# A change to a kernel

A Trainium2 kernel in raw Bass. Each change is traced through the code before it is run; then its result is given, and at the end why.

## The inputs

From the reference program:

~~~python
D_MODEL = 2048
BATCH = 1
SEQ = 256
DEPTH = 2
CHUNK = 64
HEAD_DIM = 128
N_MIX_HEADS = D_MODEL // HEAD_DIM
SB_HEADS = N_MIX_HEADS // 4
GDN_HEADS = N_MIX_HEADS // 2
SWA_HEADS = N_MIX_HEADS // 4
SWA_KV_HEADS = SWA_HEADS // 2
SB_BLOCK = 128
GDN_CONV = 4
SWA_WINDOW = 128
ROPE_THETA = 10000.0
D_FF = ((8 * D_MODEL // 3 + 255) // 256) * 256
FFN_CONV = 3
EPS = 1e-6
SB_WIDTH = SB_HEADS * HEAD_DIM
GDN_WIDTH = GDN_HEADS * HEAD_DIM
SWA_WIDTH = SWA_HEADS * HEAD_DIM
SWA_KV_WIDTH = SWA_KV_HEADS * HEAD_DIM
MIX_WIDTH = SB_WIDTH + GDN_WIDTH + SWA_WIDTH
IN_SIZES = [SB_WIDTH, SB_WIDTH, SB_WIDTH, 3 * GDN_WIDTH, GDN_WIDTH, GDN_HEADS, GDN_HEADS,
            SWA_WIDTH, SWA_KV_WIDTH, SWA_KV_WIDTH]
IN_WIDTH = int(sum(IN_SIZES))
IN_SPLIT_POINTS = [int(v) for v in np.cumsum(IN_SIZES)[:-1]]
kernel_name = "hybrid_sb_gdn_swa_convffn"
_drawn_inputs = setup_inputs
def setup_inputs(seed: int = 0) -> dict:
    key = jax.random.key(seed)
    ks = jax.random.split(key, 16)
    def normal(k, shape, scale):
        return jax.random.normal(k, shape, jnp.float32) * scale
    dt = jnp.exp(jax.random.uniform(ks[5], (DEPTH, GDN_HEADS), jnp.float32,
                                    minval=math.log(1e-3), maxval=math.log(1e-1)))
    return {
        "x": normal(ks[0], (BATCH, SEQ, D_MODEL), 1.0),
        "attn_norm": 1.0 + normal(ks[1], (DEPTH, D_MODEL), 0.02),
        "w_in": normal(ks[2], (DEPTH, D_MODEL, IN_WIDTH), D_MODEL ** -0.5),
        "gdn_conv": normal(ks[3], (DEPTH, GDN_CONV, 3 * GDN_WIDTH), GDN_CONV ** -0.5),
        "gdn_a_log": jnp.log(jax.random.uniform(ks[4], (DEPTH, GDN_HEADS), jnp.float32, minval=1.0, maxval=16.0)),
        "gdn_dt_bias": dt + jnp.log(-jnp.expm1(-dt)),
        "gdn_norm": 1.0 + normal(ks[6], (DEPTH, HEAD_DIM), 0.02),
        "swa_sinks": normal(ks[7], (DEPTH, SWA_HEADS), 1.0),
        "w_o": normal(ks[8], (DEPTH, MIX_WIDTH, D_MODEL), MIX_WIDTH ** -0.5),
        "ffn_norm": 1.0 + normal(ks[9], (DEPTH, D_MODEL), 0.02),
        "w_up": normal(ks[10], (DEPTH, D_MODEL, 2 * D_FF), D_MODEL ** -0.5),
        "ffn_conv": normal(ks[11], (DEPTH, FFN_CONV, D_FF), FFN_CONV ** -0.5),
        "ffn_conv_bias": normal(ks[12], (DEPTH, D_FF), 0.02),
        "w_down": normal(ks[13], (DEPTH, D_FF, D_MODEL), D_FF ** -0.5),
        "final_norm": 1.0 + normal(ks[14], (D_MODEL,), 0.02),
    }
def setup_inputs(seed=0):
    import zlib
    import numpy as np
    out = dict(_drawn_inputs(seed))
    spreads = {}
    factors = {'gdn_norm': 4.617,
     'swa_sinks': 64.0,
     'ffn_norm': 2.83,
     'ffn_conv_bias': 4.217,
     'final_norm': 7.764}
    for name, (base, spread) in spreads.items():
        noise = np.random.default_rng([zlib.crc32(name.encode()), seed]).standard_normal(out[name].shape)
        drawn = base * np.exp(spread * noise) if base else spread * noise
        out[name] = __import__('jax').numpy.asarray(drawn.astype(out[name].dtype))
    for name, factor in factors.items():
        out[name] = (out[name] * factor).astype(out[name].dtype)
    return out
~~~

## The kernel

This version passes the check below. Parts that the changes do not touch are left out, as marked.

~~~python
import concourse.bass as bass
from concourse import mybir
F32 = mybir.dt.float32
F32R = mybir.dt.float32r
ACT = mybir.ActivationFunctionType
ALU = mybir.AluOpType
AX = mybir.AxisListType
P = 128
D = 2048
T = 256
DEPTH = 2
KC = D // P
# ... lines 13 to 44 left out
        self.sem, self.per_layer, self.before = sem, per_layer, before
    def of(self, l, k):
        return l * self.per_layer + (self.before + k)
# ... lines 48 to 67 left out
def build(nc, units, wab, params, gate_par, consts, ident_ones, x_in, norm_w, out):
    off = [16512]
    def place(name, cols, dt=F32, at=None):
        if at is None:
            at = off[0]
            off[0] += cols * 4
        return nc.alloc_sbuf_tensor_at(name, [P, cols], dt, offset=at)[:, :]
    def here():
        return off[0]
    XT = place("residual", KC * T).rearrange("p (k t) -> p k t", k=KC)
    XHL = place("x_hi_lo", KC * 2 * T, F32R).rearrange("p (k t) -> p k t", k=KC)
# ... lines 79 to 81 left out
    w_raw = place("w_raw", SLOTS * 2048, F32, at=raw_at).rearrange("p (s k n) -> p s k n", s=SLOTS, k=4)
    PAR = place("params", 280)
    NW = place("norm_weights", NORMS * KC)
    GPAR = place("gate_params", 8)
    IO = place("ident_ones", 256)
    IDENT, ONES = IO[:, 0:128], IO[:, 128:256]
# ... lines 88 to 98 left out
    M0 = here()
    def at(name, start, cols, dt=F32):
        assert M0 + (start + cols) * 4 <= 229344, name
        return place(name, cols, dt, at=M0 + start * 4)
# ... lines 103 to 117 stand in the diff
    CY = at("conv_out", m + 4 * 260, 2 * T).rearrange("p (s t) -> p s t", s=2)
    m += 8 * T
    ST = at("gate_rows", m, T)
    COL = at("gate_cols", m + T, T).rearrange("p (t r) -> p t r", t=2)
    BE = at("beta_eg", m + 2 * T, 16).rearrange("p (t h) -> p t h", t=2)
# ... lines 123 to 131 stand in the diff
    SWS, SWP = KF[:, 0:512], KF[:, 512:1024]
    SWV, SWT = VF[:, 0:512], VF[:, 512:896]
    MID = at("mid_hi_lo", 0, F_PARTS[0] * 2 * T, F32R).rearrange("p (k t) -> p k t", k=F_PARTS[0])
    f = F_PARTS[0] * 2 * T
    GP = at("gate_in", f, 4 * 260).rearrange("p (s t) -> p s t", s=4)
    GY = at("gate_out", f + 4 * 260, 4 * T).rearrange("p (s t) -> p s t", s=4)
    VV = at("value", f + 4 * 260 + 4 * T, 4 * T).rearrange("p (s t) -> p s t", s=4)
    SQ0 = [at(f"first_squares_{j}", CONST_N + 1024 * j, 1024) for j in range(4)]
    XW0 = [at(f"first_x_times_w_{j}", CONST_N + 4096 + 1024 * j, 1024) for j in range(4)]
    f = A0
    SQ = at("squares", f, 1024)
    PART = at("part_sums", f + 1024, 4 * T).rearrange("p (s t) -> p s t", s=4)
    XW = at("x_times_w", f + 2048, 1024)
    DIAG = at("rstd_diag", f + 3072, T)
    PS = nc.alloc_psum_tensor("banks", [P, 8, 512], F32)
    def signal(name, per_layer=0, before=0):
        return Signal(nc.alloc_semaphore(name), per_layer, before)
# ... lines 149 to 153 left out
    wab_loaded = signal("wab_loaded", 16)
# ... lines 155 to 194 left out
    rr_ready = signal("rr_ready", 4)
    co_ready = signal("co_ready", 16)
    nat_ready = signal("nat_ready", 24)
    back_done = signal("back_done", 12)
# ... lines 199 to 205 stand in the diff
    qkg_ready = signal("qkg_ready", 4)
    w1_ready = signal("w1_ready", 4)
    at_ready = signal("at_ready", 4)
    bt_ready = signal("bt_ready", 24)
    e0_ready = signal("e0_ready", 4)
    x_done = signal("x_done", 24)
    xs_ready = signal("xs_ready", 20)
    dx_done = signal("dx_done", 16)
    ex_done = signal("ex_done", 20)
    d_ready = signal("d_ready", 20)
# ... lines 216 to 222 stand in the diff
    kv_done = signal("kv_done", 4)
    mt_done = signal("mt_done", 4)
    mt_ready = signal("mt_ready", 4)
    mst_done = signal("mst_done", 8)
# ... lines 227 to 280 left out
    def conv_group(name):
        return {"q": 0, "k": 8, "v": 16}[name[0]] + 4 * int(name[1]) if name[0] in "qkv" else None
    n_conv = lambda i: sum(IN_ORDER[j][0] in "qkv" for j in range(i))
    n_silu = lambda i: sum(IN_ORDER[j][0] in "qkvz" for j in range(i))
    def blk(t, i):
        return slice((2 * t + i) * P, (2 * t + i + 1) * P)
    def b4(ap):
        return ap.rearrange("p (b c) -> p b c", b=4)
# ... lines 289 to 293 left out
        return ap.rearrange("p (t i c) -> p t i c", t=2, i=2)
    def KNT(g):
        return QKVb[1][:, 512 * g:512 * g + 512]
    def QNT(g):
# ... lines 298 to 303 stand in the diff
    def _(sp):
        sp.dma_start(NW, norm_w).then_inc(nw_loaded.sem, 16)
        def load(u, s):
            sp.dma_start(w_raw[:, s].rearrange("p k n -> p (k n)"),
                         units[bass.ds(u, 1)].rearrange("a p n -> p (a n)")).then_inc(raw_ready[s], 16)
# ... lines 309 to 325 left out
    def _(pe):
        mm, tr = nc.tensor.matmul, nc.tensor.transpose
        def colsum(done):
            for t in range(2):
                for j in range(4):
                    r = mm(PS[:, 4, t:t + 1], PART[:, j, t * P:(t + 1) * P], ONES[:, 0:1],
                           start=(j == 0), stop=(j == 3))
            r.then_inc(done, 1)
        def rows(done):
            mm(PS[:, 5, 0:T], ONES, DIAG, start=True, stop=True).then_inc(done, 1)
        def layer(l):
            def gemm(u, e, n_units, slot0, rhs, ready=None, after=None, weave=None):
                for j in range(n_units):
# ... lines 339 to 342 left out
                    for n in range(4):
                        if j == 0:
                            pe.wait_ge(sum_ready.sem, sum_ready.of(l, e + (n + 1 - 4)))
                        cols = slice(n * P, (n + 1) * P)
                        for k in range(4):
                            x = rhs(4 * j + k)
                            last = j == n_units - 1 and k == 3
                            mm(PS[:, n, :], w_hi[:, s, k, cols], x, start=(j == 0 and k == 0), stop=False)
                            r = mm(PS[:, n, T:2 * T], w_lo[:, s, k, cols], x[:, 0:T], start=False, stop=last)
# ... lines 352 to 355 left out
                        if weave:
                            weave()
                    if after:
                        after(j)
# ... lines 360 to 367 stand in the diff
                pe.wait_ge(ga.sem, ga.of(l, 7))
                for t in range(2):
                    r = tr(PS[:, 6, t * P:(t + 1) * P], ST[:, t * P:(t + 1) * P], IDENT)
                r.then_inc(gate_t_done.sem, 1)
                for h in range(GH):
                    r = mm(PS[:, 7, 4 * h:4 * h + 4], IDENT[64:72, 64 + h:65 + h].to_broadcast([8, P]),
# ... lines 374 to 381 left out
            def gdn(g):
# ... lines 383 to 386 left out
                for b, c in ((4, 8), (5, 0), (6, 16)):
                    for t in range(2):
                        for i in range(2):
                            r = tr(PS[:, b, blk(t, i)], QKV[:, c + hh + i, t * P:(t + 1) * P], IDENT)
# ... lines 391 to 398 left out
                pe.wait_ge(back_ready.sem, back_ready.of(l, 3 * g + 3))
                for i in range(2):
                    r = mm(b22(PS[:, 6, :])[:, :, i, :], IDENT[0:8, hh + i:hh + i + 1].to_broadcast([8, P]),
# ... lines 402 to 413 stand in the diff
                for i in range(2):
                    r = mm(b22(PS[:, 6, :])[:, :, i, :],
                           IDENT[32:40, 32 + hh + i:33 + hh + i].to_broadcast([8, P]),
# ... lines 417 to 420 left out
                for q in range(4):
                    c = slice(q * P, (q + 1) * P)
# ... lines 423 to 425 left out
                for j in range(1, 6):
# ... lines 427 to 429 left out
                    for q in range(4):
                        c = slice(q * P, (q + 1) * P)
                        r = mm(PS[:, 5, c], bt[:, c], A[4][:, c], start=True, stop=True)
# ... lines 433 to 439 left out
                    if j < 5:
                        for q in range(4):
                            c = slice(q * P, (q + 1) * P)
                            r = mm(PS[:, 4, c], A[5][:, c], A[7][:, c], start=True, stop=True)
                        r.then_inc(dx_done.sem, 1)
                    for q in range(4):
                        c = slice(q * P, (q + 1) * P)
                        r = mm(PS[:, 6, c], A[7][:, c], A[5][:, c], start=True, stop=True)
                    r.then_inc(ex_done.sem, 1)
                    yield
# ... lines 450 to 475 stand in the diff
                        r = mm(PS[:, bank, blk(half, i)], A[4][r0:r0 + CH, blk(t, i)], A[1][r0:r0 + CH, blk(t, i)],
                               start=True, stop=True)
                r.then_inc(mt_done.sem, 1)
                yield from beats(3)
                pe.wait_ge(mt_ready.sem, mt_ready.of(l, g + 1))
                for n in (1, 2):
                    pe.wait_ge(s_ready.sem, s_ready.of(l, 3 * g + n))
                    for i in range(2):
                        r = mm(PS[:, 6, i * P:(i + 1) * P], A[8][:, blk(n - 1, i)], S_[n][:, i * P:(i + 1) * P],
# ... lines 485 to 488 left out
                for n in (1, 2, 3):
                    t, r0 = n // 2, CH * (n % 2)
                    for i in range(2):
                        c = slice(blk(t, i).start + r0, blk(t, i).start + r0 + CH)
                        r = mm(PS[r0:r0 + CH, 4, blk(t, i)], A[3][:, c], S_[n][:, i * P:(i + 1) * P],
# ... lines 494 to 497 left out
                for t in range(2):
                    for i in range(2):
                        mm(PS[:, 5, blk(t, i)], A[2][:, blk(t, i)], A[9][:, blk(t, i)], start=True, stop=False)
                        for half in range(2):
                            n = 2 * t + half
                            if n:
                                c = slice(blk(t, i).start + CH * half, blk(t, i).start + CH * (half + 1))
                                r = mm(PS[:, 5, c], S_[n][:, i * P:(i + 1) * P], QET(g)[:, c],
# ... lines 506 to 509 left out
                for q in range(4):
                    r = mm(PS[:, 6, q:q + 1], A[3][:, q * P:(q + 1) * P], ONES[:, 0:1], start=True, stop=True)
# ... lines 512 to 514 left out
                mm(PS[:, 4, :], ONES, A[4], start=True, stop=True).then_inc(orow_done.sem, 1)
                yield from beats(1)
            def sb_strand():
# ... lines 518 to 520 left out
                for h in range(SH):
# ... lines 522 to 538 left out
                    mm(PS[:, 7, 128:256], SBV[:, P:T], SBE[:, 256:384], start=False, stop=True).then_inc(
                        sb_o_done.sem, 1)
                    yield
            def sw_strand():
# ... lines 543 to 559 left out
                for h in range(WH_):
# ... lines 561 to 575 left out
                    mm(PS[:, 7, P:T], SWV[:, blk(v, 1)], SWT[:, T:T + P], start=False, stop=True).then_inc(
# ... lines 577 to 628 left out
        pe.wait_ge(part_ready.sem, part_ready.of(DEPTH, 4))
        colsum(colsum_done.sem)
        pe.wait_ge(diag_ready.sem, diag_ready.of(DEPTH, 1))
        rows(rstd_row_done.sem)
    @block.scalar
    def _(act):
        A_ = nc.scalar.activation
        def first_hi(j):
            act.wait_ge(xw_ready.sem, xw_ready.of(0, j + 1))
            A_(XHL[:, 4 * j:4 * j + 4, 0:T], XW0[j].rearrange("p (k t) -> p k t", k=4), ACT.Copy).then_inc(
# ... lines 639 to 643 left out
        def norm_tile(l, n, j):
# ... lines 645 to 656 left out
            A_(XHL[:, 4 * j:4 * j + 4, 0:T], XW.rearrange("p (k t) -> p k t", k=4), ACT.Copy).then_inc(
                xhi_ready.sem, 1)
        def rstd(l, n):
            act.wait_ge(rstd_row_done.sem, rstd_row_done.of(l, n + 1))
            A_(RSTD, PS[:, 5, 0:T], ACT.Copy).then_inc(rstd_ready.sem, 1)
        def split(turn, s, h=0):
            act.wait_ge(raw_ready[s], turn * 16 + 16)
            A_(w_hi[:, s, 2 * h:2 * h + 2].rearrange("p k n -> p (k n)"),
               w_raw[:, s, 2 * h:2 * h + 2].rearrange("p k n -> p (k n)"), ACT.Copy).then_inc(whi_ready.sem, 1)
        def split_all(turn, s):
            act.wait_ge(raw_ready[s], turn * 16 + 16)
            A_(w_hi[:, s].rearrange("p k n -> p (k n)"), w_raw[:, s].rearrange("p k n -> p (k n)"),
               ACT.Copy).then_inc(whi_ready.sem, 2)
# ... lines 670 to 679 left out
        def layer(l):
# ... lines 681 to 693 left out
            def lo(e, e4, n, u_last):
# ... lines 695 to 699 left out
                A_(LO[:, n % 2, :], PS[:, n, T:2 * T], ACT.Copy).then_inc(lo_ready.sem, 1)
# ... lines 701 to 706 left out
            def wab_hi():
                act.wait_ge(wab_loaded.sem, wab_loaded.of(l, 16))
                A_(WABH, WABR, ACT.Copy).then_inc(wabhi_ready.sem, 1)
            def in_tile(i):
# ... lines 711 to 728 left out
                def silu(n):
                    act.wait_ge(tap_done.sem, tap_done.of(l, 3 * (c0 + n) + 3))
                    A_(QKV[:, group + n, :], CY[:, n % 2, :], ACT.Silu).then_inc(silu_done.sem, 1)
# ... lines 732 to 753 left out
            def gates_strand():
                yield
                act.wait_ge(ab_done.sem, ab_done.of(l, 1))
                A_(G[0][0:64, :], PS[0:64, 4, T:2 * T], ACT.Copy).then_inc(ga.sem, 1)
# ... lines 758 to 775 left out
            def gdn(g):
# ... lines 777 to 782 left out
                for n, (b, dst) in enumerate(((4, KNT(g)), (5, QNT(g)), (6, QET(g)))):
                    act.wait_ge(back_done.sem, back_done.of(l, 3 * g + n + 1))
                    A_(dst, PS[:, b, :], ACT.Copy).then_inc(back_ready.sem, 1)
# ... lines 786 to 791 left out
                for j in range(1, 6):
                    act.wait_ge(x_done.sem, x_done.of(l, 6 * g + j + 1))
                    if j == 1:
                        act.wait_ge(w1_ready.sem, w1_ready.of(l, g + 1))
                        act.wait_ge(qkg_ready.sem, qkg_ready.of(l, g + 1))
                    A_(A[7], PS[:, 5, :], ACT.Copy).then_inc(xs_ready.sem, 1)
# ... lines 798 to 808 stand in the diff
                A_(A[8][:, T:2 * T], PS[:, 6, 0:T], ACT.Copy).then_inc(mt_ready.sem, 1)
                yield from beats(3)
                for n in (1, 2):
                    yield from beats(2)
# ... lines 813 to 815 left out
                A_(A[5], PS[:, 5, :], ACT.Copy, scale=PAR[:, PAR_GN:PAR_GN + 1]).then_inc(os_ready.sem, 1)
# ... lines 817 to 819 left out
            def sb_strand():
                yield from beats(4)
                for h in range(SH):
                    act.wait_ge(sb_z_done.sem, sb_z_done.of(l, h + 1))
                    A_(SBZ, PS[:, 7, 0:384], ACT.Copy, scale=SCALE).then_inc(sb_zs.sem, 1)
                    A_(SBV[:, 0:P], PS[:, 7, 384:512], ACT.Copy).then_inc(sb_v.sem, 1)
# ... lines 826 to 834 left out
                    A_(SBV[:, P:T], PS[:, 7, 384:512], ACT.Copy).then_inc(sb_v.sem, 1)
                    yield from beats(2)
                    act.wait_ge(sb_o_done.sem, sb_o_done.of(l, h + 1))
                    A_(SBX[:, h, :], PS[:, 7, 0:T], ACT.Copy).then_inc(sb_out.sem, 1)
                    yield
            def sw_strand():
                yield from beats(8 + 3 + 6 + 1)
                act.wait_ge(sw_vt_done.sem, sw_vt_done.of(l, 1))
                A_(SWV, PS[:, 7, :], ACT.Copy).then_inc(sw_v.sem, 1)
                yield
                for h in range(WH_):
# ... lines 846 to 852 left out
                    A_(SWT, PS[:, 7, 0:384], ACT.Copy).then_inc(sw_pt.sem, 1)
                    yield
                    act.wait_ge(sw_o_done.sem, sw_o_done.of(l, h + 1))
                    A_(SWX[:, h, :], PS[:, 7, 0:T], ACT.Copy).then_inc(sw_out.sem, 1)
                    yield
            def o_hi(kg):
# ... lines 859 to 868 left out
                A_(XHL[:, 4 * kg:4 * kg + 4, 0:T], src, ACT.Copy).then_inc(ohi_ready.sem, 1)
            def up_pair(i, part, first=False):
# ... lines 871 to 879 left out
                def tap0(n):
                    act.wait_ge(chunk_done.sem, chunk_done.of(l, e + (n + 1)))
                    A_(GY[:, n, :], GP[:, n, 2:2 + T], ACT.Identity,
                       scale=PAR[:, bass.ds(fc + (PAR_FCW + 2 * FC + n), 1)],
                       bias=PAR[:, bass.ds(fc + (PAR_FB + n), 1)]).then_inc(gtap0_ready.sem, 1)
# ... lines 885 to 898 left out
                def hi(n):
                    act.wait_ge(gated_done.sem, gated_done.of(l, fc + (n + 1)))
                    A_(MID[:, bass.ds(i * 4 + n, 1), 0:T], VV[:, n:n + 1, :], ACT.Copy).then_inc(
# ... lines 902 to 955 left out
    def _(dve):
        V = nc.vector
# ... lines 958 to 966 left out
        def norm_tile(l, n, j):
# ... lines 968 to 971 left out
            V.tensor_tensor(XHL[:, 4 * j:4 * j + 4, T:2 * T], XW.rearrange("p (k t) -> p k t", k=4),
                            XHL[:, 4 * j:4 * j + 4, 0:T].bitcast(F32), ALU.subtract).then_inc(
                                xlo_ready.sem, 1)
        def rstd(l, n):
            dve.wait_ge(colsum_done.sem, colsum_done.of(l, n + 1))
            V.tensor_scalar(MS2, PS[:, 4, 0:2], 1.0 / D, EPS, ALU.mult, ALU.add).then_inc(ms_ready.sem, 1)
            dve.wait_ge(r_ready.sem, r_ready.of(l, n + 1))
            V.tensor_tensor(DIAG.rearrange("p (t c) -> p t c", t=2), IDENT.unsqueeze(1).to_broadcast([P, 2, P]),
                            R2.unsqueeze(2).to_broadcast([P, 2, P]), ALU.mult).then_inc(diag_ready.sem, 1)
# ... lines 981 to 1004 left out
        def layer(l):
# ... lines 1006 to 1029 left out
            def wab_lo():
                dve.wait_ge(wabhi_ready.sem, wabhi_ready.of(l, 1))
                V.tensor_tensor(WABL, WABR, WABH.bitcast(F32), ALU.subtract).then_inc(wablo_ready.sem, 1)
# ... lines 1033 to 1061 left out
            def gates_strand():
# ... lines 1063 to 1067 left out
                V.tensor_tensor(G[2][0:64, :], G[1][0:64, :], RSTD[0:64, :], ALU.mult).then_inc(gd.sem, 1)
# ... lines 1069 to 1075 left out
                V.tensor_scalar(G[5][0:8, :], G[5][0:8, :], EXPA[0:8, :], -1.0, ALU.mult, ALU.mult).then_inc(
# ... lines 1077 to 1088 left out
                V.tensor_scalar(ST[0:8, :], G[6][0:8, :], -1.0, None, ALU.mult).then_inc(gd.sem, 1)
# ... lines 1090 to 1096 left out
                V.tensor_tensor(BE, COL[:, :, 32:40], COL[:, :, 64:72], ALU.mult).then_inc(
# ... lines 1098 to 1102 left out
            def gdn(g):
                hh = 2 * g
                for n, a in enumerate((6, 7)):
                    dve.wait_ge(sqn_ready.sem, sqn_ready.of(l, 2 * g + n + 1))
                    V.tensor_reduce(SS[:, 4 * n:4 * n + 4], b4(A[a]), AX.X, ALU.add).then_inc(ss_ready.sem, 1)
# ... lines 1108 to 1110 left out
                V.tensor_tensor(b22(A[2]), b22(PS[:, 6, :]),
                                COL[:, :, 32 + hh:34 + hh].unsqueeze(3).to_broadcast([P, 2, 2, P]),
                                ALU.mult).then_inc(nat_ready.sem, 1)
                yield from beats(3)
                for n, (a, b, c, need) in enumerate(((0, 4, 1, 1), (3, 4, 0, 1), (1, 4, 2, 2), (4, 5, 3, 3),
# ... lines 1116 to 1118 left out
                    V.tensor_tensor(b4(A[a]), b4(PS[:, b, :]), tb(f_), ALU.mult).then_inc(nat_ready.sem, 1)
# ... lines 1120 to 1124 left out
                        r = V.scalar_tensor_tensor(out=A[6][:, blk(t, i)], in0=PS[:, 6, blk(t, i)],
                                                   scalar=COL[:, t, hh + i:hh + i + 1], in1=con["gmask"],
                                                   op0=ALU.subtract, op1=ALU.max)
                r.then_inc(gm_ready.sem, 1)
# ... lines 1129 to 1140 stand in the diff
                                ALU.subtract).then_inc(d_ready.sem, 1)
                yield
                for j in range(1, 6):
                    yield
# ... lines 1145 to 1154 left out
                V.tensor_copy(S_[1], PS[:, 4, 0:2 * P]).then_inc(s_ready.sem, 1)
                yield from beats(3)
                for n in (1, 2):
                    kvu = PS[:, 5, 0:2 * P] if n == 1 else PS[:, 4, 2 * P:4 * P]
                    dve.wait_ge(s_ready.sem, s_ready.of(l, 3 * g + n))
                    for i in range(2):
                        c = slice(i * P, (i + 1) * P)
                        r = V.scalar_tensor_tensor(out=S_[n + 1][:, c], in0=S_[n][:, c],
                                                   scalar=DEC[:, 4 * (hh + i) + n:4 * (hh + i) + n + 1],
                                                   in1=kvu[:, c], op0=ALU.mult, op1=ALU.add)
# ... lines 1165 to 1167 left out
                    V.tensor_tensor(S_[n + 1], S_[n + 1], PS[:, 6, 0:2 * P], ALU.subtract).then_inc(s_ready.sem, 1)
# ... lines 1169 to 1177 left out
                V.tensor_scalar(MSO, PS[:, 6, 0:4], 1.0 / P, EPS, ALU.mult, ALU.add).then_inc(mso_ready.sem, 1)
                dve.wait_ge(ro_ready.sem, ro_ready.of(l, g + 1))
                V.tensor_tensor(b4(A[4]), IDENT.unsqueeze(1).to_broadcast([P, 4, P]), tb(RO),
                                ALU.mult).then_inc(odiag_ready.sem, 1)
# ... lines 1182 to 1184 left out
                V.tensor_tensor(pair(QKV, hh), b22(A[5]), b22(PS[:, 4, :]), ALU.mult).then_inc(gdn_out.sem, 1)
                yield from beats(1)
            def sb_strand():
                yield from beats(4)
                for h in range(SH):
# ... lines 1190 to 1193 left out
                    V.tensor_tensor(SBL, SBL, con["sbmask"], ALU.mult).then_inc(sb_sp.sem, 1)
# ... lines 1195 to 1200 left out
            def sw_strand():
                yield from beats(8)
                for c in range(3):
# ... lines 1204 to 1207 left out
                    V.tensor_tensor(SWP.rearrange("p (a t) -> p a t", a=2),
                                    PS[:, 7, :].rearrange("p (a t) -> p a t", a=2),
                                    con["sin"].unsqueeze(1).to_broadcast([P, 2, T]), ALU.mult).then_inc(xsin.sem, 1)
# ... lines 1211 to 1216 left out
                for h in range(WH_):
# ... lines 1218 to 1220 left out
                    V.scalar_tensor_tensor(out=SWS, in0=PS[:, 7, :], scalar=SCALE, in1=con["swaadd"],
                                           op0=ALU.mult, op1=ALU.add).then_inc(sw_s.sem, 1)
# ... lines 1223 to 1225 left out
                    V.tensor_scalar(NM, MX, PAR[:, PAR_SK + h:PAR_SK + h + 1], -1.0, ALU.max, ALU.mult).then_inc(
# ... lines 1227 to 1234 left out
                    V.tensor_tensor(p3, p3, REC.unsqueeze(2).to_broadcast([P, 2, T]), ALU.mult).then_inc(
# ... lines 1236 to 1239 left out
            def o_lo(kg):
                src = (QKV[:, 0:4, :], SBX[:, 0:4, :], QKV[:, 4:8, :], SWX[:, 0:4, :])[kg]
                dve.wait_ge(ohi_ready.sem, ohi_ready.of(l, kg + 1))
                V.tensor_tensor(XHL[:, 4 * kg:4 * kg + 4, T:2 * T], src,
                                XHL[:, 4 * kg:4 * kg + 4, 0:T].bitcast(F32), ALU.subtract).then_inc(
                                    olo_ready.sem, 1)
            def up_pair(i, part, first=False):
# ... lines 1247 to 1255 left out
                def taps(n):
                    for q in range(2):
# ... lines 1258 to 1261 left out
                        V.scalar_tensor_tensor(out=GY[:, n, :], in0=GP[:, n, 1 - q:1 - q + T],
                                               scalar=PAR[:, bass.ds(fc + (PAR_FCW + (1 - q) * FC + n), 1)],
                                               in1=GY[:, n, :], op0=ALU.mult, op1=ALU.add).then_inc(
# ... lines 1265 to 1270 left out
                def low(n):
                    dve.wait_ge(midhi_ready.sem, midhi_ready.of(l, fc + (n + 1)))
                    V.tensor_tensor(MID[:, bass.ds(i * 4 + n, 1), T:2 * T], VV[:, n:n + 1, :],
                                    MID[:, bass.ds(i * 4 + n, 1), 0:T].bitcast(F32), ALU.subtract).then_inc(
# ... lines 1275 to 1326 left out
        V.tensor_tensor(x4, x4, NW[:, NORMS * KC - 4:NORMS * KC].unsqueeze(2).to_broadcast([P, 4, T]),
                        ALU.mult).then_inc(last_xw.sem, 1)
        dve.wait_ge(rstd_ready.sem, rstd_ready.of(DEPTH, 1))
        dve.wait_ge(fin_xw.sem, 3)
        dve.wait_ge(last_xw.sem, 1)
        for j in range(4):
            x4 = XT[:, 4 * j:4 * j + 4, :]
            V.tensor_tensor(x4, x4, RSTD.unsqueeze(1).to_broadcast([P, 4, T]), ALU.mult).then_inc(fin_y.sem, 1)
    @block.gpsimd
    def _(pool):
        Q = nc.gpsimd
        pool.sem_inc(chunk_done.sem, 2)
        pool.wait_ge(nw_loaded.sem, 16)
        for j in range(4):
            pool.wait_ge(x_loaded[j].sem, 16)
            nc.gpsimd.tensor_tensor(XW0[j].rearrange("p (k t) -> p k t", k=4), XT[:, 4 * j:4 * j + 4, :],
                                    NW[:, 4 * j:4 * j + 4].unsqueeze(2).to_broadcast([P, 4, T]),
                                    ALU.mult).then_inc(xw_ready.sem, 1)
        pool.wait_ge(io_loaded.sem, 16)
        def power(dst, src, n, done):
            Q.tensor_tensor(dst, src, MHALF[:, 0:n], ALU.pow).then_inc(done, 1)
        def layer(l):
            def finish(e, n, dst):
                pool.wait_ge(sum_ready.sem, sum_ready.of(l, e + (n + 1)))
                Q.tensor_tensor(dst, SUM[:, n % 2, :], RSTD, ALU.mult).then_inc(chunk_done.sem, 1)
            def residual(e, n, x):
                pool.wait_ge(sum_ready.sem, sum_ready.of(l, e + (n + 1)))
                Q.tensor_tensor(x, x, SUM[:, n % 2:n % 2 + 1, :], ALU.add).then_inc(chunk_done.sem, 1)
            def norm_xw(n, j):
# ... lines 1356 to 1358 left out
                w = NW[:, bass.ds(l * (2 * KC) + (n * KC + 4 * j), 4)]
                Q.tensor_tensor(XW.rearrange("p (k t) -> p k t", k=4), XT[:, 4 * j:4 * j + 4, :],
                                w.unsqueeze(2).to_broadcast([P, 4, T]), ALU.mult).then_inc(xw_ready.sem, 1)
            Q.dma_start(PAR[:, 0:PAR_N], params[bass.ds(l, 1)].rearrange("a p n -> p (a n)")).then_inc(
# ... lines 1363 to 1369 stand in the diff
            pool.wait_ge(ms_ready.sem, ms_ready.of(l, 1))
            power(R2, MS2, 2, r_ready.sem)
            def gdn_strand():
                yield from beats(10)
                for g in range(4):
                    yield from gdn(g)
            def gdn(g):
# ... lines 1377 to 1386 left out
                Q.tensor_tensor(r3(CO[:, 0, :]), r3(rk), BE[:, :, hh:hh + 2], ALU.mult).then_inc(co_ready.sem, 1)
                Q.tensor_tensor(r3(CO[:, 1, :]), r3(rk), COL[:, :, 96 + hh:98 + hh], ALU.mult).then_inc(
                    co_ready.sem, 1)
                Q.tensor_scalar(CO[:, 2, :], rq, SCALE, None, ALU.mult).then_inc(co_ready.sem, 1)
                pool.wait_ge(co_ready.sem, co_ready.of(l, 4 * g + 3))
                Q.tensor_tensor(r3(CO[:, 3, :]), r3(CO[:, 2, :]), COL[:, :, 64 + hh:66 + hh], ALU.mult).then_inc(
                    co_ready.sem, 1)
                yield from beats(8 + 2 + 2)
                pool.wait_ge(at_ready.sem, at_ready.of(l, g + 1))
                for j in range(6):
# ... lines 1397 to 1400 left out
                    Q.tensor_tensor(b4(bt), b4(A[3]),
                                    con["level"][:, j * P:(j + 1) * P].unsqueeze(1).to_broadcast([P, 4, P]),
                                    ALU.mult).then_inc(bt_ready.sem, 1)
# ... lines 1404 to 1413 left out
                Q.tensor_tensor(b22(A[5]), b22(A[5]), pair(Z, hh), ALU.mult).then_inc(oz_ready.sem, 1)
# ... lines 1415 to 1419 left out
            def sb_strand():
                yield from beats(4)
                for h in range(SH):
# ... lines 1423 to 1425 left out
                    Q.tensor_tensor(SBM, SBZ, con["sbadd"], ALU.add).then_inc(sb_zm.sem, 1)
# ... lines 1427 to 1429 left out
            def sw_strand():
                yield from beats(8)
                for c in range(3):
# ... lines 1433 to 1437 left out
                    Q.tensor_tensor(SWS.rearrange("p (a t) -> p a t", a=2), SWX[:, 2 * c:2 * c + 2, :],
                                    con["cos"].unsqueeze(1).to_broadcast([P, 2, T]), ALU.mult).then_inc(xcos.sem, 1)
# ... lines 1440 to 1475 left out
            zeros = IDENT[:, 0:8].rearrange("p (s c) -> p s c", s=4)
# ... lines 1477 to 1479 left out
            for part in range(2):
                with pool.Fori(0, F_PARTS[part] // 4) as i:
# ... lines 1482 to 1486 left out
                    for n in range(4):
                        pool.wait_ge(sum_ready.sem, sum_ready.of(l, e + (4 + n + 1)))
                        Q.tensor_tensor(VV[:, n, :], SUM[:, n % 2, :], RSTD, ALU.mult).then_inc(
# ... lines 1490 to 1492 left out
                        Q.tensor_tensor(VV[:, n, :], VV[:, n, :], GY[:, n, :], ALU.mult).then_inc(
# ... lines 1494 to 1506 left out
        for j in range(3):
            pool.wait_ge(sq_ready.sem, sq_ready.of(DEPTH, j + 1))
            pool.wait_ge(xw_ready.sem, xw_ready.of(DEPTH, j + 1))
            x4 = XT[:, 4 * j:4 * j + 4, :]
            k = NORMS * KC - KC + 4 * j
            Q.tensor_tensor(x4, x4, NW[:, k:k + 4].unsqueeze(2).to_broadcast([P, 4, T]), ALU.mult).then_inc(
                fin_xw.sem, 1)
        pool.wait_ge(ms_ready.sem, ms_ready.of(DEPTH, 1))
# ... lines 1515 to 1518 left out
def _shape_constants():
    import numpy as np
    c = {}
    i = np.arange(128)
    rot = np.zeros((128, 128), np.float32)
# ... lines 1524 to 1526 left out
    c["negu"] = -(i[:, None] >= i[None, :]).astype(np.float32)
    c["negone"] = -np.ones((128, 128), np.float32)
    up = (i[None, :] > i[:, None]).astype(np.float32)
    c["sbmask"] = np.concatenate([up, np.ones((128, 128), np.float32), up], 1)
    c["sbadd"] = np.where(c["sbmask"] > 0, 0.0, -1e30).astype(np.float32)
    half = 64
    inv = np.float32(10000.0) ** (-np.arange(half, dtype=np.float32) / np.float32(half))
    ang = (np.arange(256, dtype=np.float32)[:, None] * inv[None, :].astype(np.float32)).astype(np.float32)
    c["cos"] = np.tile(np.cos(ang).T, (2, 1)).astype(np.float32)
    c["sin"] = np.tile(np.sin(ang).T, (2, 1)).astype(np.float32)
    q = np.arange(128)
    k = np.arange(256)
    m = []
    for t in range(2):
        nq, nk = (2 * t + q // 64)[:, None], (k // 64)[None, :]
        m.append(np.where((nk == nq) | (nk == nq - 1), 0.0, -1e30))
    c["swaadd"] = np.concatenate(m, 1).astype(np.float32)
    same = (i[:, None] // 64 == i[None, :] // 64)
    c["gmask"] = np.where(same & (i[None, :] >= i[:, None]), 0.0, 1e30).astype(np.float32)
    lev = []
    for j in range(6):
        b = 2 ** j
        lev.append(((i[:, None] // (2 * b) == i[None, :] // (2 * b)) & (i[:, None] // b % 2 == 0)
                    & (i[None, :] // b % 2 == 1)).astype(np.float32))
    c["level"] = np.concatenate(lev, 1)
    c["reset"] = np.tile((np.arange(256) % 64 != 0).astype(np.float32), (128, 1))
    return np.ascontiguousarray(np.concatenate([c[n] for n in CONST], 1))
# ... lines 1554 to 1560 stand in the diff
    in_cols = [cols[n] for n in IN_ORDER]
    for l in range(DEPTH):
        u = l * U_LAYER
        for c in in_cols:
            for k in range(4):
                units[u] = _unit(a["w_in"][l, k * 512:(k + 1) * 512, c:c + 512])
                u += 1
        k_rows = [512, 0, 1024, 1536]
        for half in range(2):
            for n in range(4):
                for k in k_rows[2 * half:2 * half + 2]:
                    units[u] = _unit(a["w_o"][l, k:k + 512, n * 512:(n + 1) * 512])
                    u += 1
        f0 = 0
        for part in F_PARTS:
            for i in range(part // 4):
                for base in (0, DFF):
                    c = base + (f0 + 4 * i) * 128
                    for k in range(4):
                        units[u] = _unit(a["w_up"][l, k * 512:(k + 1) * 512, c:c + 512])
                        u += 1
            for n in range(4):
                for k in range(part // 4):
                    r = (f0 + 4 * k) * 128
                    units[u] = _unit(a["w_down"][l, r:r + 512, n * 512:(n + 1) * 512])
# ... lines 1586 to 1593 stand in the diff
        par[l, :, PAR_GN] = a["gdn_norm"][l]
        par[l, :, PAR_SK:PAR_SK + 4] = a["swa_sinks"][l][None, :]
    gate = np.stack([a["gdn_a_log"], a["gdn_dt_bias"]], 2)
    x = np.ascontiguousarray(a["x"][0].T.reshape(16, 128, 256).transpose(1, 0, 2))
# ... lines 1598 to 1604 stand in the diff
    import concourse.bacc as bacc
    from concourse.bass_utils import run_bass_kernel_spmd
    arrays = _layout({k: np.asarray(v) for k, v in inputs.items()})
    nc = bacc.Bacc("TRN2", target_bir_lowering=False, num_devices=1)
# ... lines 1609 to 1613 left out
    return y.transpose(1, 0, 2).reshape(2048, 256).T.reshape(1, 256, 2048)
~~~

## The check

Each version is built for the chip and then run in the instruction-level simulator with its race detector on. The run must end, and the outputs must be finite and agree with the reference within bounds. A version can fail by a data race, a semaphore race, a deadlock, NaN or inf, wrong values, a read of memory that it has not written, or a refusal by the build. The simulator fills memory that was never written with NaN and refuses most reads of bytes that still belong to an earlier tile. The race detector takes semaphore waits and drains, with what follows from them, as order. Queue order serves between TensorE's matmuls and transposes, except in the row-tile case below; on another engine it does not order a compute instruction's write after an earlier compute instruction's read, whatever the distance. It also counts as data races, when nothing orders them, two engines on one PSUM bank and 32-partition quadrant, reads included; two matmuls from different row tiles of one tiling mode into one bank and quadrant; and two Pool instructions in which different Q7 cores both read or both write the same 16 partitions, the cores being counted from each operand's start partition. A wait on an engine's compute instruction covers its earlier compute instructions. Most reads of SBUF or PSUM bytes last written under another tensor's name are refused, padding included.

## Change 1, to the kernel above

~~~diff
--- before.py
+++ after.py
@@ -103,15 +103,17 @@
     CON = at("consts", 0, CONST_N)
     con = {n: CON[:, CONST_AT[n]:CONST_AT[n] + w] for n, w in CONST.items()}
     m = CONST_N
-    QKV = at("gdn_qkv", m, 24 * T).rearrange("p (c t) -> p c t", c=24)
-    QKVb = [at(f"gdn_qkv_{i}", m + i * 8 * T, 8 * T) for i in range(3)]
+    qkv = at("gdn_qkv", m, 24 * T)
+    QKV = qkv.rearrange("p (c t) -> p c t", c=24)
+    QKV3 = qkv.rearrange("p (a c) -> p a c", a=3)
+    QKVb = [QKV3[:, i, :] for i in range(3)]
     m += 24 * T
     Z = at("gdn_z", m, 8 * T).rearrange("p (c t) -> p c t", c=8)
     m += 8 * T
     SBX = at("sb_qkv", m, 12 * T).rearrange("p (c t) -> p c t", c=12)
-    WABH = at("wab_hi", m, 1024, F32R).rearrange("p (k n) -> p k n", k=KC)
-    WABL = at("wab_lo", m + 1024, 1024, F32R).rearrange("p (k n) -> p k n", k=KC)
-    WABR = at("wab_raw", m + 1024, 1024).rearrange("p (k n) -> p k n", k=KC)
+    WAB_N = 64 * (KC + 1)
+    WABH, WABL = at("wab_hi", m, WAB_N, F32R), at("wab_lo", m + WAB_N, WAB_N, F32R)
+    WABR = at("wab_raw", m + WAB_N, WAB_N)
     m += 12 * T
     SWX = at("swa_qkv", m, 8 * T).rearrange("p (c t) -> p c t", c=8)
     CV = at("conv_in", m, 4 * 260).rearrange("p (s t) -> p s t", s=4)
@@ -123,9 +125,10 @@
     DEC = at("chunk_decay", m + 2 * T + 16, 32)
     m += 2 * T + 48
     A0 = m
-    A = [at(f"scratch{i}", A0 + 512 * i, 512) for i in range(10)]
+    A3D = at("scratch", A0, 10 * 512).rearrange("p (a c) -> p a c", a=10)
+    A = [A3D[:, i, :] for i in range(10)]
     G = [at(f"gate_tmp{i}", A0 + 2048 + T * i, T) for i in range(8)]
-    S_ = [None] + [at(f"state{n}", A0 + 6 * 512 + 256 * (n - 1), 256) for n in (1, 2, 3)]
+    S_ = [None] + [A[n // 3 + 6][:, 256 * ((n - 1) % 2):256 * ((n - 1) % 2 + 1)] for n in (1, 2, 3)]
     KF, VF = QKVb[1][:, 0:1024], QKVb[2][:, 0:1024]
     SBZ, SBE, SBV = KF[:, 0:384], KF[:, 384:768], KF[:, 768:1024]
     SBL, SBM = VF[:, 0:384], VF[:, 384:768]
@@ -199,7 +202,6 @@
     back_ready = signal("back_ready", 12)
     grow_done = signal("grow_done", 4)
     beta_done = signal("beta_done", 4)
-    kk_done = signal("kk_done", 4)
     qk_done = signal("qk_done", 4)
     gm_ready = signal("gm_ready", 4)
     e1_ready = signal("e1_ready", 4)
@@ -216,7 +218,6 @@
     e_ready = signal("e_ready", 20)
     u_done = signal("u_done", 4)
     wdt_done = signal("wdt_done", 4)
-    wd_done = signal("wd_done", 4)
     u_ready = signal("u_ready", 4)
     wdt_ready = signal("wdt_ready", 4)
     wd_ready = signal("wd_ready", 4)
@@ -298,6 +299,7 @@
         return QKVb[0][:, 512 * g:512 * g + 512]
     def QET(g):
         return QKVb[2][:, 512 * g:512 * g + 512]
+    PAIR = PS[:, 4:6, :].rearrange("p b (q c) -> p (b q) c", q=2)
     block = nc.Block()
     block.__enter__()
     @block.sync
@@ -360,8 +362,9 @@
             def gates_strand():
                 pe.wait_ge(wablo_ready.sem, wablo_ready.of(l, 1))
                 for k in range(KC):
-                    mm(PS[0:64, 4, :], WABH[:, k, :], XHL[:, k, :], start=(k == 0), stop=False)
-                    r = mm(PS[0:64, 4, T:2 * T], WABL[:, k, :], XHL[:, k, 0:T], start=False, stop=(k == KC - 1))
+                    c = slice(64 * k, 64 * k + P)
+                    mm(PS[:, 4, :], WABH[:, c], XHL[:, k, :], start=(k == 0), stop=False)
+                    r = mm(PS[:, 4, T:2 * T], WABL[:, c], XHL[:, k, 0:T], start=False, stop=(k == KC - 1))
                 r.then_inc(ab_done.sem, 1)
                 yield from beats(12)
                 pe.wait_ge(gd.sem, gd.of(l, 10))
@@ -402,12 +405,9 @@
                            ST[0:8, :].rearrange("p (t c) -> p t c", t=2), start=True, stop=True)
                 r.then_inc(grow_done.sem, 1)
                 for q in range(4):
-                    c = slice(q * P, (q + 1) * P)
-                    r = mm(PS[:, 4, c], KNT(g)[:, c], KNT(g)[:, c], start=True, stop=True)
-                r.then_inc(kk_done.sem, 1)
-                for q in range(4):
-                    c = slice(q * P, (q + 1) * P)
-                    r = mm(PS[:, 5, c], KNT(g)[:, c], QNT(g)[:, c], start=True, stop=True)
+                    c = slice(512 * g + q * P, 512 * g + (q + 1) * P)
+                    r = mm(PAIR[:, q, :].rearrange("p (a c) -> p a c", a=2), QKV3[:, 1, c], QKV3[:, 0:2, c],
+                           start=True, stop=True)
                 r.then_inc(qk_done.sem, 1)
                 yield from beats(2)
                 pe.wait_ge(gm_ready.sem, gm_ready.of(l, g + 1))
@@ -450,26 +450,23 @@
                 pe.wait_ge(e_ready.sem, e_ready.of(l, 5 * g + 5))
                 for q in range(4):
                     c = slice(q * P, (q + 1) * P)
-                    r = mm(PS[:, 4, c], A[5][:, c], A[2][:, c], start=True, stop=True)
+                    r = mm(PAIR[:, q, :].rearrange("p (a c) -> p a c", a=2), A[5][:, c], A3D[:, 0:3:2, c],
+                           start=True, stop=True)
                 r.then_inc(u_done.sem, 1)
                 for q in range(4):
                     c = slice(q * P, (q + 1) * P)
-                    r = mm(PS[:, 5, c], A[0][:, c], A[5][:, c], start=True, stop=True)
+                    r = mm(PS[:, 6, c], A[0][:, c], A[5][:, c], start=True, stop=True)
                 r.then_inc(wdt_done.sem, 1)
-                for q in range(4):
-                    c = slice(q * P, (q + 1) * P)
-                    r = mm(PS[:, 6, c], A[5][:, c], A[0][:, c], start=True, stop=True)
-                r.then_inc(wd_done.sem, 1)
                 yield from beats(3)
                 pe.wait_ge(u_ready.sem, u_ready.of(l, g + 1))
-                pe.wait_ge(wdt_ready.sem, wdt_ready.of(l, g + 1))
+                pe.wait_ge(wd_ready.sem, wd_ready.of(l, g + 1))
                 for n, bank, half in ((0, 4, 0), (2, 4, 1), (1, 5, 0)):
                     t, r0 = n // 2, CH * (n % 2)
                     for i in range(2):
                         r = mm(PS[:, bank, blk(half, i)], A[1][r0:r0 + CH, blk(t, i)], A[2][r0:r0 + CH, blk(t, i)],
                                start=True, stop=True)
                 r.then_inc(kv_done.sem, 1)
-                pe.wait_ge(wd_ready.sem, wd_ready.of(l, g + 1))
+                pe.wait_ge(wdt_ready.sem, wdt_ready.of(l, g + 1))
                 for n, bank, half in ((1, 5, 1), (2, 6, 0)):
                     t, r0 = n // 2, CH * (n % 2)
                     for i in range(2):
@@ -798,11 +795,10 @@
                     yield
                     yield
                 act.wait_ge(u_done.sem, u_done.of(l, g + 1))
-                A_(A[2], PS[:, 4, :], ACT.Copy).then_inc(u_ready.sem, 1)
+                A_(b4(A[2]), PAIR[:, :, P:2 * P], ACT.Copy).then_inc(u_ready.sem, 1)
+                A_(b4(A[4]), PAIR[:, :, 0:P], ACT.Copy).then_inc(wd_ready.sem, 1)
                 act.wait_ge(wdt_done.sem, wdt_done.of(l, g + 1))
-                A_(A[3], PS[:, 5, :], ACT.Copy).then_inc(wdt_ready.sem, 1)
-                act.wait_ge(wd_done.sem, wd_done.of(l, g + 1))
-                A_(A[4], PS[:, 6, :], ACT.Copy).then_inc(wd_ready.sem, 1)
+                A_(A[3], PS[:, 6, :], ACT.Copy).then_inc(wdt_ready.sem, 1)
                 yield from beats(3)
                 act.wait_ge(mt_done.sem, mt_done.of(l, g + 1))
                 A_(A[8][:, 0:T], PS[:, 5, T:2 * T], ACT.Copy)
@@ -1129,12 +1125,11 @@
                 yield from beats(2)
                 dve.wait_ge(e1_ready.sem, e1_ready.of(l, g + 1))
                 dve.wait_ge(qk_done.sem, qk_done.of(l, g + 1))
-                V.tensor_tensor(A[9], PS[:, 5, :], A[7], ALU.mult).then_inc(qkg_ready.sem, 1)
+                V.tensor_tensor(b4(A[9]), PAIR[:, :, 0:P], b4(A[7]), ALU.mult).then_inc(qkg_ready.sem, 1)
                 dve.wait_ge(beta_done.sem, beta_done.of(l, g + 1))
                 V.tensor_tensor(A[6], PS[:, 6, :], A[7], ALU.mult).then_inc(w1_ready.sem, 1)
-                dve.wait_ge(kk_done.sem, kk_done.of(l, g + 1))
                 dve.wait_ge(w1_ready.sem, w1_ready.of(l, g + 1))
-                V.tensor_tensor(A[3], PS[:, 4, :], A[6], ALU.mult).then_inc(at_ready.sem, 1)
+                V.tensor_tensor(b4(A[3]), PAIR[:, :, P:2 * P], b4(A[6]), ALU.mult).then_inc(at_ready.sem, 1)
                 yield from beats(5)
                 dve.wait_ge(x_done.sem, x_done.of(l, 6 * g + 1))
                 V.tensor_tensor(b4(A[4]), IDENT.unsqueeze(1).to_broadcast([P, 4, P]), b4(PS[:, 4, :]),
@@ -1363,7 +1358,7 @@
                 par_loaded.sem, 16)
             Q.dma_start(GPAR[0:8, 0:2], gate_par[bass.ds(l, 1)].rearrange("a p n -> p (a n)")).then_inc(
                 par_loaded.sem, 16)
-            Q.dma_start(WABR, wab[bass.ds(l, 1)].rearrange("a p k n -> p (a k) n")).then_inc(wab_loaded.sem, 16)
+            Q.dma_start(WABR, wab[bass.ds(l, 1)].rearrange("a p n -> p (a n)")).then_inc(wab_loaded.sem, 16)
             Q.dma_start(CON, consts).then_inc(par_loaded.sem, 16)
             Q.memset(ST, 0.0).then_inc(pads_ready.sem, 1)
             Q.memset(CV[:, :, 0:3], 0.0)
@@ -1554,7 +1549,7 @@
 def _layout(a):
     import numpy as np
     units = np.zeros((U_ALL + SLOTS, 128, 2048), np.float32)
-    wab = np.zeros((DEPTH, 128, 16, 64), np.float32)
+    wab = np.zeros((DEPTH, 128, 17, 64), np.float32)
     par = np.zeros((DEPTH, 128, PAR_N), np.float32)
     cols = {"q0": 1536, "k0": 2560, "v0": 3584, "q1": 2048, "k1": 3072, "v1": 4096, "z0": 4608, "z1": 5120,
             "sb0": 0, "sb1": 512, "sb2": 1024, "sw0": 5648, "sw1": 6160}
@@ -1586,8 +1581,8 @@
                     u += 1
             f0 += part
         ab = a["w_in"][l, :, 5632:5648].reshape(16, 128, 16).transpose(1, 0, 2)
-        wab[l, :, :, 0:8] = ab[:, :, 0:8]
-        wab[l, :, :, 32:40] = ab[:, :, 8:16]
+        wab[l, :, 0:16, 0:8] = ab[:, :, 0:8]
+        wab[l, :, 0:16, 32:40] = ab[:, :, 8:16]
         par[l, :, PAR_GC:PAR_GC + 96] = a["gdn_conv"][l].reshape(96, 128).T
         par[l, :, PAR_FCW:PAR_FCW + 132] = a["ffn_conv"][l].reshape(132, 128).T
         par[l, :, PAR_FB:PAR_FB + 44] = a["ffn_conv_bias"][l].reshape(44, 128).T
@@ -1598,7 +1593,7 @@
     io = np.concatenate([np.eye(128, dtype=np.float32), np.ones((128, 128), np.float32)], 1)
     norms = [a[n][l] for l in range(DEPTH) for n in ("attn_norm", "ffn_norm")] + [a["final_norm"]]
     nw = np.ascontiguousarray(np.concatenate([w.reshape(16, 128).T for w in norms], 1))
-    return {"units": units, "wab": wab, "params": par, "gate_par": np.ascontiguousarray(gate),
+    return {"units": units, "wab": wab.reshape(DEPTH, 128, 17 * 64), "params": par, "gate_par": np.ascontiguousarray(gate),
             "consts": _shape_constants(), "ident_ones": io, "x_in": x, "norm_w": nw}
 def kernel(**inputs):
     import numpy as np
~~~

### Trace

1. The hunks in order.
 - `qkv` becomes one tensor with views `QKV`, `QKV3` and `QKVb`. `WABH`, `WABL` and `WABR` grow from 1024 to `WAB_N` = 64·17 = 1088 columns and become flat.
 - `A` becomes ten slices of `A3D`, and `S_` becomes slices of `A[6]` and `A[7]`.
 - `kk_done` and `wd_done` are removed.
 - `PAIR` is a view of banks 4 and 5.
 - The gate GEMM uses 128-column stationaries and writes all partitions of bank 4.
 - KK and QK fuse into `PAIR`. U and WD fuse into `PAIR`, and WDT moves to bank 6. The waits on `wd_ready` and `wdt_ready` swap.
 - ACT and DVE readers follow the new places.
 - The WAB DMA and the host layout get 17 blocks.

2. Addresses. `S_[1]`: 1//3+6 = 6, columns 0:256. `S_[2]`: A[6], 256·(1%2) gives 256:512. `S_[3]`: 3//3+6 = 7, columns 0:256. The old offsets were A0+3072, +3328 and +3584, which are the same bytes. `QKVb[i]` starts at m+2048i, as before. The ends of both regions are unchanged, and fewer names now cover the bytes, so no read gains a foreign last writer. `G` keeps its own name over A[4] to A[7]. The gate chain reads only what it wrote as `gate_tmp`, and `gdn` writes `A` anew.

3. WAB space. WABH covers m..m+1088, and WABL and WABR cover m+1088..m+2176, inside SBX's 3072. Trip k=0 reads columns 0:128, k=7 reads 448:576, and k=15 reads 960:1088, the last valid column. The host array is zero in block 16, `reshape(DEPTH, 128, 17 * 64)` gives rows of 1088, and the DMA sends [128, 1088] to `WABR`. Are all 1088 columns written under the name that reads them? `A_(WABH, WABR, ...)` and `V.tensor_tensor(WABL, WABR, WABH...)` cover the whole tensors, so yes.

4. New bytes of the WAB area: SBX chunk 8 begins at m+2048 and now holds 128 columns of WABL. Could the projection overwrite them before the gate GEMM has read them? Chunks 0 to 7 already held WAB data, so they already need the GEMM finished. Chunk 8 belongs to a later `sb` tile if `IN_ORDER` has sb0 before sb2. That list is left out; the printed `cols` has sb0, sb1, sb2. Pool writes chunks after `sum_ready`, which descends from PE groups. A small doubt stays.
 For the next layer, the area lies over the FFN buffers, where the last tail bytes may reach `GY`. Pool's `VV*GY` feeds `gated_done`, the MID splits, the down GEMM and then `sum_ready`, on which Pool's `residual` waits. The next DMA on Pool's queue comes after that, so the extra bytes are ordered with the rest.

5. Gate values. Output row r below 64 is weight column 64k+r of block k, as before. Rows 64 to 127 accumulate block k+1 against x of k, which is finite and unused: `A_(G[0][0:64, :], PS[0:64, 4, T:2 * T]...)` reads the lower half. Does the full-height write meet another engine in quadrants 2 and 3? The earlier user is `colsum`, read by DVE as `PS[:, 4, 0:2]` over all partitions; the old write already shared quadrants 0 and 1 with that same instruction, so its order covers the rest. The later transposes into bank 4 are on PE. First-start clears the bank for all four quadrants, so no stale sum enters.

6. KK/QK shapes. `PAIR` is [128, 4, 256]: q=0 is bank 4 0:256, q=1 bank 4 256:512, q=2 bank 5 0:256, q=3 bank 5 256:512. Each matmul stays in one bank, with N=256. The moving operand `QKV3[:, 0:2, c]` gives Q then K, with c = 512g+128q; for g=3, q=3 that is 1920:2048, in range. So columns 0:P hold KᵀQ and P:2P hold KᵀK. DVE takes 0:P into `A[9]` and P:2P into `A[3]`, which matches the old banks 5 and 4. Every later dim of the operands is a step within the partition, so dim 0 is lawful.

7. KK/QK order. Were banks 4 and 5 both free where the fused group starts? The removed KK and QK loops stood with no wait between them, so whatever guards bank 5 precedes KK too. DVE waits `qk_done`, whose increment sits on the last of four matmuls; the Trainium skill's tensor engine page says matmuls complete in program order, so both halves are there. Dropping the `kk_done` wait loses nothing, because `dve.wait_ge(qk_done.sem, ...)` comes earlier on that queue. When is the pair reused? Bank 4 is next written by PE's transposes of `A[8]`, which need `bt`; Pool makes `bt` after `at_ready`, which is on the `A[3]` read and covers the `A[9]` read as well. Bank 5 is written later still. The overwrite of `A[7]` by ACT keeps its waits on `w1_ready` and `qkg_ready`.

8. U/WD. `A3D[:, 0:3:2, c]` picks slices 0 and 2, shape [128, 2, 128], step 1024. The result columns are A5ᵀA0 (WD) in 0:P and A5ᵀA2 (U) in P:2P. ACT sends P:2P to `A[2]` and 0:P to `A[4]`, the right way round. WDT = A0ᵀA5 goes to bank 6 and to `A[3]`. The three old groups also ran without a wait between them after `e_ready` 5g+5, so banks 4, 5 and 6 were all free there; bank 5's last X was copied by `xs_ready`, which the E matmul consumed.

9. Is ACT's `A[4]` write early? It now follows `u_done` alone. `A[4]` was read by the x matmuls on PE, earlier than `u_done`, and any DVE reading of it precedes `e_ready`, on which PE waited. WDT, possibly still running, reads A[0] and A[5] only. The `A[2]` write also follows the last fused matmul. While ACT reads banks 4 and 5, PE writes bank 6: separate banks. The Trainium skill's advanced engine page allows one instruction to read several PSUM banks.

10. KV and M. PE waits `u_ready` and `wd_ready`, the second being on ACT's last read of the pair, then writes banks 4 and 5 from A[1] and A[2]. Then `wdt_ready`, on the read of bank 6, precedes the bank 6 write for n=2. `A[4]` was ready already. Row tiles: bank 4 takes n=0 and 2, both r0=0; bank 5 takes n=1 twice, r0=64; bank 6 takes n=2, r0=0. No mix of the two 64-row tiles arises in a bank. `A[3]` is used by PE only after `wdt_ready`.

11. Progress. PE issues both increments before its waits; ACT gives `u_ready`, `wd_ready`, `wdt_ready` in that order, and PE asks in that order. Each is incremented once per g, 4 per layer, matching the constants. The yields are unchanged. No printed line still names `kk_done` or `wd_done`; the left-out ones cannot be checked.

12. Operand legality. DVE's fused reads have one PSUM input each, and their 4x128 shapes agree with `b4`. The ACT copies have fp32 on both sides. The gate stationaries are F32R, 128 wide like `w_hi`. PAIR's merge (b q) has strides 512 and 256 with q=2, so it is one uniform step.

13. Weighing. No fault was found. The riskiest new access is the read of `PAIR` over both banks while PE goes on; `wd_ready` before the KV writes and `at_ready` through `bt` before the x writes close it. The remaining doubt is the left-out `IN_ORDER` and the builder's handling of the stepped slice. The forecast is that the version passes.

Verdict before the run: it passes the check (chance of passing: 86 in 100).

### Result

The version passed the check.

## Why change 1 passed

A near version read memory that it had not written, or went out of bounds:

~~~text
RuntimeError: Attempt to read data for sbuf tensor gdn_q_k_v_64 (id: 21) accessed memory that's potentially conflicting with
  - gdn_qkv_1_66 (line 74, 
~~~

From that version to this one:

~~~diff
--- before.py
+++ after.py
@@ -104,7 +104,8 @@
     con = {n: CON[:, CONST_AT[n]:CONST_AT[n] + w] for n, w in CONST.items()}
     m = CONST_N
-    QKV = at("gdn_qkv", m, 24 * T).rearrange("p (c t) -> p c t", c=24)
-    QKV3 = at("gdn_q_k_v", m, 24 * T).rearrange("p (a c) -> p a c", a=3)
-    QKVb = [at(f"gdn_qkv_{i}", m + i * 8 * T, 8 * T) for i in range(3)]
+    qkv = at("gdn_qkv", m, 24 * T)
+    QKV = qkv.rearrange("p (c t) -> p c t", c=24)
+    QKV3 = qkv.rearrange("p (a c) -> p a c", a=3)
+    QKVb = [QKV3[:, i, :] for i in range(3)]
     m += 24 * T
     Z = at("gdn_z", m, 8 * T).rearrange("p (c t) -> p c t", c=8)
@@ -125,8 +126,8 @@
     m += 2 * T + 48
     A0 = m
-    A = [at(f"scratch{i}", A0 + 512 * i, 512) for i in range(10)]
+    A3D = at("scratch", A0, 10 * 512).rearrange("p (a c) -> p a c", a=10)
+    A = [A3D[:, i, :] for i in range(10)]
     G = [at(f"gate_tmp{i}", A0 + 2048 + T * i, T) for i in range(8)]
-    A3D = at("scratch", A0, 10 * 512).rearrange("p (a c) -> p a c", a=10)
-    S_ = [None] + [at(f"state{n}", A0 + 6 * 512 + 256 * (n - 1), 256) for n in (1, 2, 3)]
+    S_ = [None] + [A[n // 3 + 6][:, 256 * ((n - 1) % 2):256 * ((n - 1) % 2 + 1)] for n in (1, 2, 3)]
     KF, VF = QKVb[1][:, 0:1024], QKVb[2][:, 0:1024]
     SBZ, SBE, SBV = KF[:, 0:384], KF[:, 384:768], KF[:, 768:1024]
~~~

The place most easily broken is the fused moving operand `QKV3[:, 0:2, c]`. One matmul reads Q and K together, so both must have been last written under the tensor name that the read uses. ACT writes them through `KNT(g)` and `QNT(g)`, which are slices of `QKVb[1]` and `QKVb[0]`. `QKVb = [QKV3[:, i, :] for i in range(3)]` makes these slices of the one allocation `gdn_qkv`, so writer and reader share a name.

The near version placed `QKV3` as `gdn_q_k_v` and each `QKVb[i]` as `gdn_qkv_{i}` over the same bytes. Its message refuses a read of `gdn_q_k_v` in conflict with `gdn_qkv_1`, the name that holds K. The reading instruction is likely the fused KK/QK matmul, since it is the printed code that reads `QKV3`. The deciding rule comes from the stated check and the message: most reads of bytes last written under another tensor's name are refused, and this one was. The bytes themselves are the right ones.

`A3D[:, 0:3:2, c]` meets the same rule. Here `A` and `S_` are slices of the tensor `scratch`, whereas the near version kept `scratch{i}` and `state{n}` apart. That second read was not reached in its run.

The fused results are also routed correctly: `P:2P` goes to `A[3]` and `A[2]`, and `0:P` to `A[9]` and `A[4]`.

On a chip. No chip run of this version is shown, and a pass in the simulator leaves that open.

The trace in hindsight. The forecast was right. Steps 6 to 10 recount correctly: four 256-column blocks in banks 4 and 5, operand slices 0 and 2 with step 1024, one row tile per bank in the KV and M groups. Step 2 decided the naming risk in one clause, "no read gains a foreign last writer", without following ACT's write through `KNT(g)` to the `QKV3` read; step 13 ranked `PAIR` above it. Step 4 rested on the left-out `IN_ORDER` and a guess about `GY`, and step 11 on unseen lines for the removed signals. The pass settles, for the simulator, the overlap of SBX chunk 8, the removed signals and the builder's handling of the stepped slice.

To carry over. When one instruction starts to read several formerly separate buffers through a new wide view, check that whatever last wrote those bytes before the read reached them through the same allocation, since this check refuses most reads of bytes last written under another tensor's name.
